# Separate completion semaphores for the key-projection tiles, with the shared tile-evacuation counters renumbered

A Trainium2 kernel in raw Bass, reviewed for correctness before it was run.

## The reference

~~~python
import jax, jax.numpy as jnp
from jax import lax
import numpy as np
D_MODEL = 1024
BATCH = 1
SEQ = 512
DEPTH = 2
DEC_BATCH = 8
DEC_SEQ = 16
PAST_LEN = 1024
CHUNK = 64
N_META = 16
Q_BLOCK = 128
EPS = 1e-6
MLA_HEADS = 8
QK_NOPE = 64
QK_ROPE = 32
V_HEAD = 64
Q_LORA = 256
KV_LORA = 128
ROPE_THETA = 10000.0
HG_HEADS = 4
HG_DK = 128
HG_DV = 128
D_FF = 2816
CONV_W = 3
MLA_WIDTH = MLA_HEADS * V_HEAD
HG_KW = HG_HEADS * HG_DK
HG_WIDTH = HG_HEADS * HG_DV
MIX_WIDTH = MLA_WIDTH + HG_WIDTH
IN_WIDTH = Q_LORA + KV_LORA + QK_ROPE + 2 * HG_KW + 2 * HG_WIDTH
kernel_name = 'hymba_mla_hgrn2_convglu_stream_step'
def rmsnorm(x, w):
    xf = x.astype(jnp.float32)
    y = xf * lax.rsqrt(jnp.mean(xf * xf, axis=-1, keepdims=True) + EPS)
    return (y * w.astype(jnp.float32)).astype(x.dtype)
def rope(x, pos):
    half = QK_ROPE // 2
    inv = ROPE_THETA ** (-jnp.arange(half, dtype=jnp.float32) / half)
    ang = pos.astype(jnp.float32)[:, None] * inv
    ang = ang.reshape((ang.shape[0],) + (1,) * (x.ndim - 3) + (half,))
    cos, sin = jnp.cos(ang), jnp.sin(ang)
    xf = x.astype(jnp.float32)
    x1, x2 = xf[..., :half], xf[..., half:]
    return jnp.concatenate([x1 * cos - x2 * sin, x1 * sin + x2 * cos], axis=-1).astype(x.dtype)
def split_in(z):
    sizes = (Q_LORA, KV_LORA, QK_ROPE, HG_KW, HG_KW, HG_WIDTH, HG_WIDTH)
    outs, off = [], 0
    for s in sizes:
        outs.append(z[..., off:off + s])
        off += s
    return outs
def mla_core(q_lat, q_pe, kv_lat, k_pe, q_pos, k_pos):
    scale = (QK_NOPE + QK_ROPE) ** -0.5
    s = (jnp.einsum('bthr,bsr->bhts', q_lat, kv_lat)
         + jnp.einsum('bthp,bsp->bhts', q_pe, k_pe)).astype(jnp.float32) * scale
    allowed = (q_pos // CHUNK)[:, None] >= (k_pos // CHUNK)[None, :]
    s = jnp.where(allowed[None, None], s, -jnp.inf)
    p = jax.nn.softmax(s, axis=-1).astype(kv_lat.dtype)
    return jnp.einsum('bhts,bsr->bthr', p, kv_lat)
def mla_prompt(q_lat, q_pe, kv_lat, k_pe, pos):
    L = q_lat.shape[1]
    outs = []
    for start in range(0, L, Q_BLOCK):
        stop = min(start + Q_BLOCK, L)
        last_chunk = (stop - 1 - N_META) // CHUNK
        kmax = min(L, N_META + (last_chunk + 1) * CHUNK)
        outs.append(mla_core(q_lat[:, start:stop], q_pe[:, start:stop], kv_lat[:, :kmax],
                             k_pe[:, :kmax], pos[start:stop], pos[:kmax]))
    return jnp.concatenate(outs, axis=1)
def hgrn_chunk(S, q, gl, k, v):
    C = q.shape[1]
    G = jnp.cumsum(gl, axis=1)
    G_last = G[:, -1]
    o_inter = jnp.einsum('bthk,bhkv->bthv', q * jnp.exp(G), S)
    tri = jnp.tril(jnp.ones((C, C), dtype=bool))
    diff = G[:, :, None] - G[:, None, :]
    decay = jnp.exp(jnp.where(tri[None, :, :, None, None], diff, -jnp.inf))
    A = jnp.einsum('bthk,btshk,bshk->bhts', q, decay, k)
    o = o_inter + jnp.einsum('bhts,bshv->bthv', A, v)
    S_new = jnp.exp(G_last)[..., None] * S + jnp.einsum('bshk,bshv->bhkv', k * jnp.exp(G_last[:, None] - G), v)
    return S_new, o
def hgrn2(hq, hf, hi, hg, lb, gain, S0, is_prompt):
    B, T, _ = hq.shape
    f32 = jnp.float32
    q = jax.nn.silu(hq.astype(f32)).reshape(B, T, HG_HEADS, HG_DK)
    zf = hf.astype(f32).reshape(B, T, HG_HEADS, HG_DK)
    lbh = lb.reshape(HG_HEADS, HG_DK)
    f = lbh + (1.0 - lbh) * jax.nn.sigmoid(zf)
    gl = jnp.log(f)
    k = (1.0 - lbh) * jax.nn.sigmoid(-zf)
    v = hi.astype(f32).reshape(B, T, HG_HEADS, HG_DV)
    S0 = S0.astype(f32)
    if is_prompt:
        n_pad = (-T) % CHUNK
        n_chunks = (T + n_pad) // CHUNK
        def to_chunks(a):
            a = jnp.pad(a, ((0, 0), (n_pad, 0), (0, 0), (0, 0)))
            return a.reshape(B, n_chunks, CHUNK, HG_HEADS, a.shape[-1]).swapaxes(0, 1)
        def step(S, xs):
            return hgrn_chunk(S, *xs)
        S_new, o = lax.scan(step, S0, (to_chunks(q), to_chunks(gl), to_chunks(k), to_chunks(v)))
        o = o.swapaxes(0, 1).reshape(B, n_chunks * CHUNK, HG_HEADS, HG_DV)[:, n_pad:]
    else:
        S_new, o = hgrn_chunk(S0, q, gl, k, v)
    o = rmsnorm(o, gain) * jax.nn.silu(hg.astype(f32).reshape(B, T, HG_HEADS, HG_DV))
    return o.reshape(B, T, HG_WIDTH).astype(hq.dtype), S_new
def token_mixers(h, pos, p, lb, kv_past, pe_past, past_pos, S0, is_prompt):
    B, T, _ = h.shape
    c_q, c_kv, k_pe, hq, hf, hi, hg = split_in(h @ p['w_in'])
    q = (rmsnorm(c_q, p['q_norm']) @ p['w_uq']).reshape(B, T, MLA_HEADS, QK_NOPE + QK_ROPE)
    q_nope = q[..., :QK_NOPE]
    q_pe = rope(q[..., QK_NOPE:], pos)
    kv_lat = rmsnorm(c_kv, p['kv_norm'])
    k_pe = rope(k_pe, pos)
    q_lat = jnp.einsum('bthd,rhd->bthr', q_nope, p['w_uk'])
    if is_prompt:
        o_lat = mla_prompt(q_lat, q_pe, kv_lat, k_pe, pos)
    else:
        o_lat = mla_core(q_lat, q_pe,
                         jnp.concatenate([kv_past.astype(kv_lat.dtype), kv_lat], axis=1),
                         jnp.concatenate([pe_past.astype(k_pe.dtype), k_pe], axis=1),
                         pos, jnp.concatenate([past_pos, pos]))
    o_a = jnp.einsum('bthr,rhd->bthd', o_lat, p['w_uv']).reshape(B, T, MLA_WIDTH)
    o_b, S_new = hgrn2(hq, hf, hi, hg, lb, p['hg_out_norm'], S0, is_prompt)
    y = jnp.concatenate([o_a, o_b], axis=-1) @ p['w_out']
    return y, kv_lat, k_pe, S_new
def conv_ffn(h, p, buf):
    u = h @ p['w_ffn_up']
    a, v = u[..., :D_FF], u[..., D_FF:]
    T = a.shape[1]
    ext = jnp.concatenate([buf.astype(a.dtype), a], axis=1)
    w = p['ffn_conv_w']
    c = p['ffn_conv_b'] + sum(ext[:, j:j + T] * w[j] for j in range(CONV_W))
    out = (jax.nn.silu(c) * v) @ p['w_ffn_down']
    return out, ext[:, -(CONV_W - 1):]
def layer(x, pos, p, lb, kv_past, pe_past, past_pos, S0, conv_buf, is_prompt):
    h = rmsnorm(x, p['norm_mix_pre'])
    mix, kv_lat, k_pe, S_new = token_mixers(h, pos, p, lb, kv_past, pe_past, past_pos, S0, is_prompt)
    x = x + rmsnorm(mix, p['norm_mix_post'])
    h = rmsnorm(x, p['norm_ffn_pre'])
    f, buf = conv_ffn(h, p, conv_buf)
    x = x + rmsnorm(f, p['norm_ffn_post'])
    return x, kv_lat, k_pe, S_new, buf
def setup_inputs(seed: int = 0) -> dict:
    key = jax.random.key(seed)
    ks = jax.random.split(key, 26)
    f32 = jnp.float32
    def nrm(k, shape, scale=1.0):
        return jax.random.normal(k, shape, f32) * scale
    def gain(k, shape):
        return 1.0 + 0.05 * jax.random.normal(k, shape, f32)
    return {
        'x_prompt': nrm(ks[0], (BATCH, SEQ, D_MODEL)),
        'x_sample': nrm(ks[1], (DEC_BATCH, DEC_SEQ, D_MODEL)),
        'cache_kv_latent': nrm(ks[2], (DEPTH, DEC_BATCH, PAST_LEN, KV_LORA)),
        'cache_k_rope': nrm(ks[3], (DEPTH, DEC_BATCH, PAST_LEN, QK_ROPE)),
        'state_hgrn': nrm(ks[4], (DEPTH, DEC_BATCH, HG_HEADS, HG_DK, HG_DV), 0.5),
        'state_ffn_conv': nrm(ks[5], (DEPTH, DEC_BATCH, CONV_W - 1, D_FF)),
        'meta_tokens': nrm(ks[6], (N_META, D_MODEL)),
        'w_in': nrm(ks[7], (DEPTH, D_MODEL, IN_WIDTH), D_MODEL ** -0.5),
        'norm_mix_pre': gain(ks[8], (DEPTH, D_MODEL)),
        'norm_mix_post': gain(ks[9], (DEPTH, D_MODEL)),
        'q_norm': gain(ks[10], (DEPTH, Q_LORA)),
        'kv_norm': gain(ks[11], (DEPTH, KV_LORA)),
        'w_uq': nrm(ks[12], (DEPTH, Q_LORA, MLA_HEADS * (QK_NOPE + QK_ROPE)), Q_LORA ** -0.5),
        'w_uk': nrm(ks[13], (DEPTH, KV_LORA, MLA_HEADS, QK_NOPE), KV_LORA ** -0.5),
        'w_uv': nrm(ks[14], (DEPTH, KV_LORA, MLA_HEADS, V_HEAD), KV_LORA ** -0.5),
        'hg_lower_bounds': 1.0 + 0.1 * jax.random.normal(ks[15], (DEPTH, HG_KW), f32),
        'hg_out_norm': gain(ks[16], (DEPTH, HG_DV)),
        'w_out': nrm(ks[17], (DEPTH, MIX_WIDTH, D_MODEL), MIX_WIDTH ** -0.5),
        'norm_ffn_pre': gain(ks[18], (DEPTH, D_MODEL)),
        'norm_ffn_post': gain(ks[19], (DEPTH, D_MODEL)),
        'w_ffn_up': nrm(ks[20], (DEPTH, D_MODEL, 2 * D_FF), D_MODEL ** -0.5),
        'ffn_conv_w': nrm(ks[21], (DEPTH, CONV_W, D_FF), CONV_W ** -0.5),
        'ffn_conv_b': nrm(ks[22], (DEPTH, D_FF), 0.01),
        'w_ffn_down': nrm(ks[23], (DEPTH, D_FF, D_MODEL), D_FF ** -0.5),
        'final_norm': gain(ks[24], (D_MODEL,)),
    }
def reference(x_prompt, x_sample, cache_kv_latent, cache_k_rope, state_hgrn, state_ffn_conv,
              meta_tokens, w_in, norm_mix_pre, norm_mix_post, q_norm, kv_norm, w_uq, w_uk, w_uv,
              hg_lower_bounds, hg_out_norm, w_out, norm_ffn_pre, norm_ffn_post, w_ffn_up,
              ffn_conv_w, ffn_conv_b, w_ffn_down, final_norm):
    lb_sm = jax.nn.softmax(hg_lower_bounds.astype(jnp.float32), axis=0)
    lb_all = jnp.cumsum(lb_sm, axis=0) - lb_sm[0]
    B = x_prompt.shape[0]
    Bs, Ts = x_sample.shape[0], x_sample.shape[1]
    meta = jnp.broadcast_to(meta_tokens.astype(x_prompt.dtype)[None], (B, N_META, D_MODEL))
    xp = jnp.concatenate([meta, x_prompt], axis=1)
    pos_p = jnp.arange(xp.shape[1], dtype=jnp.int32) - N_META
    past_pos = jnp.arange(cache_kv_latent.shape[2], dtype=jnp.int32)
    pos_s = cache_kv_latent.shape[2] + jnp.arange(Ts, dtype=jnp.int32)
    xs = x_sample
    p_kv, p_pe, p_S, p_buf = [], [], [], []
    s_kv, s_pe, s_S, s_buf = [], [], [], []
    for l in range(DEPTH):
        p = {'w_in': w_in[l], 'norm_mix_pre': norm_mix_pre[l], 'norm_mix_post': norm_mix_post[l],
             'q_norm': q_norm[l], 'kv_norm': kv_norm[l], 'w_uq': w_uq[l], 'w_uk': w_uk[l],
             'w_uv': w_uv[l], 'hg_out_norm': hg_out_norm[l], 'w_out': w_out[l],
             'norm_ffn_pre': norm_ffn_pre[l], 'norm_ffn_post': norm_ffn_post[l],
             'w_ffn_up': w_ffn_up[l], 'ffn_conv_w': ffn_conv_w[l], 'ffn_conv_b': ffn_conv_b[l],
             'w_ffn_down': w_ffn_down[l]}
        S0_p = jnp.zeros((B, HG_HEADS, HG_DK, HG_DV), jnp.float32)
        buf0_p = jnp.zeros((B, CONV_W - 1, D_FF), xp.dtype)
        xp, kv, pe, S, buf = layer(xp, pos_p, p, lb_all[l], None, None, None, S0_p, buf0_p, True)
        p_kv.append(kv); p_pe.append(pe); p_S.append(S); p_buf.append(buf)
        xs, kv, pe, S, buf = layer(xs, pos_s, p, lb_all[l], cache_kv_latent[l], cache_k_rope[l],
                                   past_pos, state_hgrn[l], state_ffn_conv[l], False)
        s_kv.append(kv); s_pe.append(pe); s_S.append(S); s_buf.append(buf)
    y_prompt = rmsnorm(xp[:, N_META:], final_norm)
    y_sample = rmsnorm(xs, final_norm)
    return (y_prompt, y_sample,
            jnp.stack(p_kv), jnp.stack(p_pe), jnp.stack(p_S), jnp.stack(p_buf),
            jnp.stack(s_kv), jnp.stack(s_pe), jnp.stack(s_S), jnp.stack(s_buf))
_drawn_inputs = setup_inputs
def setup_inputs(seed=0):
    import zlib
    import numpy as np
    out = dict(_drawn_inputs(seed))
    spreads = {}
    factors = {'q_norm': 4.356, 'ffn_conv_b': 6.862}
    for name, (base, spread) in spreads.items():
        noise = np.random.default_rng([zlib.crc32(name.encode()), seed]).standard_normal(out[name].shape)
        drawn = base * np.exp(spread * noise) if base else spread * noise
        out[name] = __import__('jax').numpy.asarray(drawn.astype(out[name].dtype))
    for name, factor in factors.items():
        out[name] = (out[name] * factor).astype(out[name].dtype)
    return out
~~~

## The kernel before

This version failed with a semaphore race:

~~~text
SemaphoreRace: Activation (I-15043) increments semaphore 126:evac0 from 14 to 15 and is not ordered after DVE (I-18942)'s wait for it >= 14, which can be met by DVE (I-18938) (incremented it to 14) and also by this update: on hardware the wait may pass after either.
~~~

Parts that the change does not touch are left out, as marked.

~~~python
from contextlib import ExitStack
import numpy as np
import concourse.bass as bass
from concourse import mybir
F32 = mybir.dt.float32
F32R = mybir.dt.float32r
U8 = mybir.dt.uint8
BF16 = mybir.dt.bfloat16
ALU = mybir.AluOpType
ACT = mybir.ActivationFunctionType
AX_X = mybir.AxisListType.X
P = 128
D = 1024
KD = D // P
DEPTH = 2
META = 16
SEQ = 512
DB, DT = 8, 16
SAMP = DB * DT
PT = META + SEQ
T = PT + SAMP
HALF = T // 2
PAST = 1024
PC = PAST // P
CH = 64
HM, NOPE, ROPE, VH = 8, 64, 32, 64
QL, KL = 256, 128
HG = 4
FF = 2816
KF = FF // P
FH = KF // 2
EPS = 1e-6
SCALE = float(NOPE + ROPE) ** -0.5
BIG = float(2.0 ** 100)
EXT = PT + 2 + DB * (DT + 2)
LEVELS = [64, 32, 16, 8, 4, 2, 1, 0]
MASK_AT = [0, 64, 128, 192, 520, 848, 1176, 1504, 1648]
W_PIECE = 1024
N_IN, N_UQ, N_OUT, N_UP, N_DOWN = 20, 2, KD, 2 * FH, FH
PIECES = N_IN + N_UQ + N_OUT + 2 * (N_UP + N_DOWN)
P_UQ = N_IN
P_OUT = P_UQ + N_UQ
P_UP = [P_OUT + N_OUT, P_OUT + N_OUT + N_UP + N_DOWN]
P_DOWN = [p + N_UP for p in P_UP]
RAW, SPL = 2, 3
T_HG = 0
T_LAT = T_HG + 4 * HG
T_UQ = T_LAT + 4
Q_ORDER = [0, 1, 2, 3, 6, 7, 5, 4]
T_UK = T_UQ + HM
T_OUT = T_UK + HM // 2
T_UP = [T_OUT + KD, T_OUT + KD + 2 * FH + KD]
T_DOWN = [t + 2 * FH for t in T_UP]
TILES = T_DOWN[1] + KD
C_MIXPRE, C_MIXPOST, C_FFNPRE, C_FFNPOST = 0, 8, 16, 24
C_QN, C_KVN, C_HGN, C_LB0, C_LB1, C_FIN, C_CB, C_CW = 32, 34, 35, 36, 40, 44, 52, 74
NCOL = C_CW + 3 * KF
def build(nc, a):
    ctx = ExitStack()
    sems = {}
    def sb(stack, name, shape, dt=F32):
        return stack.enter_context(nc.sbuf_tensor(name, shape, dt))
    with ctx:
        def S(name):
            if name not in sems:
                sems[name] = ctx.enter_context(nc.semaphore(name))
            return sems[name]
        X = sb(ctx, "X", [P, KD, T])
        Y = sb(ctx, "Y", [P, KD, T])
# ... lines 70 to 89 left out
        R = sb(ctx, "R", [P, T])
# ... lines 91 to 102 left out
        DE = sb(hg, "DE", [P, 2, T])
        Z = sb(hg, "Z", [P, 2, T])
# ... lines 105 to 115 left out
        KT = sb(pr, "KT", [P, HM, PT])
# ... lines 117 to 127 left out
        OL = sb(sa, "OL", [P, HM, SAMP])
# ... lines 129 to 148 left out
        def pb(name):
            return ctx.enter_context(nc.psum_tensor(name, [P, 1024], F32))
        G = [pb("G0"), pb("G1")]
        WA, WB = pb("WA"), pb("WB")
        def PS(tt):
            i = tt % TILES
            return WB if i in (2, T_OUT + KD - 3, T_UP[0] + 2) else WA if i in (3, T_UK, T_UP[0] + 3) else \
                G[1] if T_UK + 1 < i < T_OUT else G[0] if i == T_UK + 1 else G[tt % 2]
        def halves(ps, n=HALF, p0=0, p1=P):
            return ps[p0:p1, :].rearrange("p (a n) -> p a n", a=2)[:, :, 0:n]
        def two(ap, n=HALF):
            return ap.rearrange("p (a n) -> p a n", n=n)
        def samples(ap, w=DT):
            return ap.rearrange("p (b t) -> p b t", t=w)
        NORM_SQ = [0, 1, 1, 1, 2, 1, 1, KD, 0, KD]
        N_NORM = len(NORM_SQ)
        N_MIXPRE, N_CQ, N_CKV, N_MIXPOST, N_FFNPRE, N_FFNPOST = 0, 4, 5, 7, 8, 9
        N_HG = [1, 2, 3, 6]
        def squares(n):
            l, i = divmod(n, N_NORM)
            return l * sum(NORM_SQ) + sum(NORM_SQ[:i])
        def by_pe(n):
            return n % N_NORM not in (N_MIXPOST, N_FFNPOST)
        adder = []
        for n in range(DEPTH * N_NORM + 1):
            for _ in range(NORM_SQ[n % N_NORM]):
                name = "sq_summed" if by_pe(n) else "sq_added"
                adder.append((name, sum(x[0] == name for x in adder) + 1))
        def sums(n):
            return sum(not by_pe(i) for i in range(n))
        def sq_free(c):
            return adder[c - 2]
        LV = len(LEVELS)
        SPLITS = 4 * KD + 2
        def slot_use(tt):
            return tt // 2 + 1
        def stored(p):
            return p + 4 if p < T_LAT else p - T_LAT if p < N_IN else p
        def piece_end(g):
            l, p = divmod(g, PIECES)
            if p < N_IN:
                return "tile", l * TILES + p + 1
            if p < P_OUT:
                return "tile", l * TILES + T_UQ + 4 * (p - P_UQ) + 4
            if p < P_UP[0]:
                return "tile", l * TILES + T_OUT + p - P_OUT + 1
            for hf in range(2):
                if P_UP[hf] <= p < P_DOWN[hf]:
                    return "tile", l * TILES + T_UP[hf] + p - P_UP[hf] + 1
                if P_DOWN[hf] <= p < P_DOWN[hf] + N_DOWN:
                    i = p - P_DOWN[hf]
                    if i == N_DOWN - 1:
                        return "tile", l * TILES + T_DOWN[hf] + KD
                    return "w_mid", (2 * l + hf) * (N_DOWN - 1) + i + 1
        def down_ends(hf):
            ends = [((8 * i + 7, 0), (0, i)) for i in range(N_DOWN - 1 - 2 * hf)]
            ends += [((FH * n + FH - 1, 1), (n, None)) for n in range(KD - 2 * hf)]
            return [e for _, e in sorted(ends)]
        UNITS = [(h, j) for h in range(HM) for j in range(4)]
        NU = len(UNITS)
        def Pp(h, j):
            n, flat = unit_keys(j), tmp[:, :, :].rearrange("p a n -> p (a n)")
            if h % 2 == 0:
                return Pp_[:, (0, 144, 416, 816)[j]:(0, 144, 416, 816)[j] + n]
            c = (0, 1024, 144, 1344)[j]
            return (R2, flat, R2, Pp_)[j][:, c:c + n]
        def P_scores(j):
            c, n = (0, 144, 528, 0)[j], unit_keys(j)
            return (G[0] if j < 2 else WA)[:, c:c + n]
        P_OUT_AT = (0, 512, 1024, 896)
# ... lines 219 to 231 left out
        N_CONST = 5
        def inner(n):
            l, i = divmod(n, N_NORM)
            return (N_MIXPOST - 1) * l + i - 1
        def cols_of(x):
# ... lines 237 to 282 left out
        def _(pool):
# ... lines 284 to 292 left out
            def add_rotated(l, i):
                tt, h = l * TILES + T_UQ + i, Q_ORDER[i]
                pool.wait_ge(S(f"evac{tt % 2}"), slot_use(tt))
                pool.tensor_tensor(Y[64:96, h, :], Y[64:96, h, :], tmp[64:96, i % 2, :], ALU.add)\
                    .then_inc(S("rotated"), 1)
                pool.wait_ge(S("rotated"), l * HM + i + 1)
            def split_out(l, heads):
                pool.wait_ge(S("tile"), l * TILES + T_UQ)
                for h in heads:
                    n = l * HG + h
# ... lines 303 to 315 left out
            for l in range(DEPTH):
# ... lines 317 to 324 left out
                for i in range(4):
                    x, r = i // 2, i % 2
                    if l or i:
                        pool.wait_ge(S("qpe"), 4 * l + i)
                    pool.tensor_copy((acc, R)[x][64 + 32 * r:96 + 32 * r, 0:512].rearrange("p (b h t) -> p h b t", h=HM, t=DT),
                                           Y[64:96, :, PT + 64 * x:PT + 64 * x + 64].rearrange("p h (b t) -> p h b t", t=DT))\
                        .then_inc(S("qpe"), 1)
                pool.wait_ge(S("qpe"), 4 * l + 4)
                normalize(l)
                split_out(l, range(HG))
        @block.tensor
        def _(pe):
            def mm(out, lhsT, rhs, start=True, stop=True):
                return pe.matmul(out, lhsT, rhs, start=start, stop=stop, skip_group_check=True)
            def tr(out, in_):
                n = in_.shape[0]
                return pe.transpose(out, in_, ident[0:n, 0:n])
            def norm_sum(n, ps):
                sem, c = adder[squares(n + 1) - 1]
                pe.wait_ge(S(sem), c)
                mm(bank(ps, 1), ones[:, :], acc[:, cols_of(1)]).then_inc(S("ssum"), 1)
            def norm_sum_a(done, ps):
                pe.wait_ge(S("acc_a"), done)
                mm(bank(ps, 0), ones[:, :], acc[:, cols_of(0)]).then_inc(S("ssum_a"), 1)
            def square_half(i, x, k):
                pe.wait_ge(S("sqh"), 2 * KD * i + KD * x + k + 1)
                mm(bank(WA, x), ones[:, :], sq[:, k % 2, cols_of(x)], k == 0, k == KD - 1).then_inc(S("sqh_summed"), 1)
            def square_sum(n, k, ps=WA):
                c = squares(n) + k
                if k == 0:
                    pe.wait_ge(S("rstd"), n)
                pe.wait_ge(S("sq"), c + 1)
                for x in range(2):
                    m = mm(ps[:, 512 * x:512 * x + HALF], ones[:, :], sq[:, c % 2, HALF * x:HALF * x + HALF],
                           k == 0, k == NORM_SQ[n % N_NORM] - 1)
                m.then_inc(S("sq_summed"), 1)
            def tile_free(tt):
                last = tt - 1
                while last >= 0 and PS(last) is not PS(tt):
                    last -= 1
                if last >= 0 and (PS(tt) is G[0] or PS(tt) is G[1]):
                    pe.wait_ge(S(f"evac{last % 2}"), slot_use(last))
            def tile(tt, chunks, rh, rl, ready=None, part=None, after=None):
                lo, hi = part or (0, len(chunks))
                if lo == 0:
                    tile_free(tt)
                for i in range(lo, hi):
                    g, c, k = chunks[i]
                    pe.wait_ge(S("w_split"), g + 1)
                    if ready is not None:
                        ready(k)
                    wh, wl = whi[:, g % SPL, c:c + P], wlo[:, g % SPL, c:c + P]
                    last = i == len(chunks) - 1
                    for x in range(2):
                        o = bank(PS(tt), x)
                        cs = slice(HALF * x, HALF * x + HALF)
                        mm(o, wl, rh[:, k, cs], i == 0, False)
                        mm(o, wh, rh[:, k, cs], False, False)
                        m = mm(o, wh, rl[:, k, cs], False, last)
                    if last:
                        m.then_inc(S("tile"), 1)
                    if c + P == W_PIECE and len(chunks) == FH and not last:
                        m.then_inc(S("w_mid"), 1)
                    if after is not None:
                        after(k)
            def in_tile(l, i, part=None, ready=None, after=None):
                g = l * PIECES + i
                tile(l * TILES + i, [(g, k * P, k) for k in range(KD)], Hh, Hl, ready, part, after)
            def half_tile(tt, chunks, rh, rl, x, part, done):
                for i in range(*part):
                    g, c, k = chunks[i]
                    pe.wait_ge(S("w_split"), g + 1)
                    wh, wl = whi[:, g % SPL, c:c + P], wlo[:, g % SPL, c:c + P]
                    o, last = bank(PS(tt), x), i == len(chunks) - 1
                    mm(o, wl, rh[:, k, cols_of(x)], i == 0, False)
                    mm(o, wh, rh[:, k, cols_of(x)], False, False)
                    m = mm(o, wh, rl[:, k, cols_of(x)], False, last)
                    if last and done:
                        m.then_inc(S(done), 1)
                    if x and c + P == W_PIECE and len(chunks) == FH and not last:
                        m.then_inc(S("w_mid"), 1)
            def last_tiles(tt, chunks, rh, rl, done):
# ... lines 407 to 415 left out
            def first_two(tt, g, base, i, halves_free, between):
                for x in range(2):
                    if x:
                        tile_free(tt)
                        tile_free(tt + 1)
                    elif halves_free:
                        pe.wait_ge(S(halves_free[0]), halves_free[1])
                    for k in range(KD):
# ... lines 424 to 434 left out
            def level(l, h, lv):
# ... lines 436 to 442 left out
                if n >= 2:
                    pe.wait_ge(S("A_taken"), n - 1)
                if lv < 2 and (l or h):
                    pe.wait_ge(S("o_taken"), l * HG + h)
                bank = 512 * (lv % 2)
# ... lines 448 to 467 left out
            def turns(l, h):
                n = l * HG + h
                tv = l * TILES + T_HG + 4 * h
                pe.wait_ge(S(f"evac{tv % 2}"), slot_use(tv))
                pe.wait_ge(S("A_taken"), (n + 1) * LV)
                to_tokens(WA, hv(h)).then_inc(S("v_turned"), 1)
# ... lines 474 to 505 left out
            def meta_scores(l):
                for h in range(HM):
                    e = mm(G[0][0:META, 512 + META * h:512 + META * h + META], Y[0:100, h, 0:META], KT[0:100, h, 0:META])
                e.then_inc(S("meta_scores"), 1)
            def prompt_scores(l, h):
                for group in ((0, 1), (3, 2)):
                    if h:
                        pe.wait_ge(S("exp"), l * NU + 4 * (h - 1) + max(group) + 1)
                    for j in group:
                        n, ps = unit_keys(j), P_scores(j)
                        for c in range(0, n, 512):
                            w = min(n, c + 512)
                            e = mm(ps[:, c:w], Y[0:100, h, META + P * j:META + P * j + P], KT[0:100, h, c:w])
                    e.then_inc(S("scores"), 1)
            def meta_turn(l):
# ... lines 521 to 562 left out
            def sample_scores(l, b, part=None):
# ... lines 564 to 569 left out
                ps = (WA, G[0])[b % 2]
                xs = range(2) if part is None else (part,)
                for x in xs:
                    mm(ps[:, 512 * x:512 * x + 512], ql[:, P * b:P * b + P], ckT[:, b % 2, 512 * x:512 * x + 512], True, False)
# ... lines 574 to 601 left out
            for l in range(DEPTH):
                g0, t0, n0 = l * PIECES, l * TILES, l * N_NORM
                def sum_ffn_out(x, k):
                    if l and not x and k == 5:
                        norm_sum(n0 - N_NORM + N_FFNPOST, WA)
                first_two(t0, g0, l * SPLITS, 2 * l, ("y2a", 2 * l) if l else None, sum_ffn_out)
# ... lines 608 to 616 left out
                def fill(h, u):
                    if h + 1 == HG and u >= 8:
                        queries(u - 8)
                    else:
# ... lines 621 to 635 left out
                        square_sum(n0 + N_CQ, 1, WB)
                    level(l, h, 3)
                    fill(h, 4)
                    fill(h, 5)
                    level(l, h, 4)
                    fill(h, 6)
                    fill(h, 7)
                    if h + 1 == HG:
                        square_sum(n0 + N_CKV, 0, WB)
                    level(l, h, 5)
                    fill(h, 8)
                    level(l, h, 6)
                    fill(h, 9)
                    level(l, h, 7)
                    fill(h, 10)
                    fill(h, 11)
                    turns(l, h)
                    fill(h, 12)
                    state_sums(l, h)
                    fill(h, 13)
                    head_out(l, h)
                    fill(h, 14)
                fill(HG - 1, 15)
                pe.wait_ge(S("wA_in"), 16 * (l + 1))
                pe.wait_ge(S("kvn"), l + 1)
                def keys(p):
                    tt = t0 + T_UK + p
                    tile_free(tt)
                    for x in range(2):
                        e = mm(PS(tt)[:, 512 * x:512 * x + PT // 2], wA[:, P * p:P * p + P],
                               kvn[:, PT // 2 * x:PT // 2 * x + PT // 2])
                    e.then_inc(S("tile"), 1)
                def keys_taken(p):
                    tt = t0 + T_UK + p
                    pe.wait_ge(S(f"evac{tt % 2}"), slot_use(tt))
                def values(i):
                    cs = slice(META + P * i, META + P * i + P) if i < 4 else slice(0, META)
                    if i == 0:
                        pe.wait_ge(S("rstd"), n0 + N_HG[HG - 1] + 1)
                    elif i >= 2:
                        pe.wait_ge(S("vt"), 5 * l + i - 1)
                    c = 512 * (i % 2)
                    mm(WB[0:P if i < 4 else META, c:c + 512], kvn[:, cs], wA[:, 512:1024]).then_inc(S("values"), 1)
                pe.wait_ge(S("o_taken"), l * HG + HG)
                keys(0)
                keys(1)
                pe.wait_ge(S("s0_new"), l * HG + HG)
                square_sum(n0 + N_HG[HG - 1], 0, WB)
                keys(2)
                pe.wait_ge(S("maskrows"), 48 * (l + 1))
                keys_taken(0)
                keys_taken(1)
                prompt_scores(l, 0)
                values(0)
                values(1)
                keys(3)
                values(2)
                values(3)
                prompt_scores(l, 1)
                pe.wait_ge(S("rotated"), HM * (l + 1))
                pe.wait_ge(S("q_nope"), HM * (l + 1))
                keys_taken(2)
                keys_taken(3)
                meta_scores(l)
                values(4)
                pe.wait_ge(S("wB_in"), 16 * (l + 1))
                tile_free(t0 + T_OUT + 1)
                for h in range(HM):
                    e = mm(G[1][:, P * h:P * h + P], cpe[0:NOPE, 0, P * h:P * h + P], Y[0:NOPE, h, PT:T])
# ... lines 705 to 709 left out
                def out_tile(n, part=None):
                    tile(t0 + T_OUT + n, [(g0 + P_OUT + n, k * P, k) for k in (4, 5, 6, 7, 0, 1, 2, 3)], Hh, Hl,
                         lambda k: pe.wait_ge(S("oas_taken"), l + 1) if k < 4 else pe.wait_ge(S("ob_split"), HG * (l + 1)),
                         part)
# ... lines 714 to 749 left out
                for n in range(2, KD - 3):
                    out_tile(n)
                last_tiles(t0 + T_OUT + KD - 3, [[(g0 + P_OUT + n, k * P, k) for k in (4, 5, 6, 7, 0, 1, 2, 3)]
                                               for n in range(KD - 3, KD)], Hh, Hl, 5 * l + 3)
                def sum_mix_out(x, k):
                    if not x and k == 4:
                        norm_sum(n0 + N_MIXPOST, WA)
                first_two(t0 + T_UP[0], g0 + P_UP[0], l * SPLITS + 2 * KD + 2, 2 * l + 1, ("evac_a", 3 * l + 3), sum_mix_out)
                for hf in range(2):
                    for i in range(2 * FH):
                        if not hf and i == 3:
                            pe.wait_ge(S("rstd"), n0 + N_FFNPRE + 1)
                        if hf or i >= 3:
                            tile(t0 + T_UP[hf] + i, [(g0 + P_UP[hf] + i, k * P, k) for k in range(KD)], Hh, Hl)
                    def down(n):
# ... lines 765 to 769 left out
            for x in range(2):
                for k in range(KD):
                    square_half(2 * DEPTH, x, k)
                    if not x and k == 5:
                        norm_sum(DEPTH * N_NORM - 1, WA)
        @block.scalar
        def _(act):
            count, last = {}, []
            def did(ins, name, at=None):
                count[name] = at or count.get(name, 0) + 1
                last[:] = [name]
                ins.then_inc(S(name), 1)
            def prev():
                if last:
                    act.wait_ge(S(last[0]), count[last[0]])
            def f(*args, **kw):
                prev()
# ... lines 787 to 802 left out
            def rstd(n, ps, width, dst):
                act.wait_ge(S("sq_summed"), adder[squares(n + 1) - 1][1])
                if inner(n):
                    act.wait_ge(S("R2_used"), inner(n))
                step(f(two(dst[:, :]), halves(ps), ACT.Ln, scale=1.0 / width, bias=eps[:, 0:1]))
                did(f(dst[:, :], dst[:, :], ACT.Exp, scale=-0.5), "rstd")
            def rstd_half(x, last):
                step(f(R[:, cols_of(x)], bank(WA, x), ACT.Ln, scale=1.0 / D, bias=eps[:, 0:1]))
                did(f(R[:, cols_of(x)], R[:, cols_of(x)], ACT.Exp, scale=-0.5), last)
            def rstd_post_a(r):
                act.wait_ge(S("ssum_a"), r)
# ... lines 814 to 827 left out
            def split_xh(l, i, c_w, x, k):
                did(f(Hh[:, k, cols_of(x)], X[:, k, cols_of(x)], ACT.Copy, scale=cols[:, l, c_w + k:c_w + k + 1]), "hh")
                square_xh(i, x, k)
            def hi_part(n, dst, src):
                act.wait_ge(S("hf"), n + 1)
                did(f(dst, src, ACT.Copy), "hh")
            def take(tt, dst, src=None, func=ACT.Copy, **kw):
                act.wait_ge(S("tile"), tt + 1)
                return f(dst, halves(G[tt % 2]) if src is None else src, func, **kw)
            def evac(tt, ins):
                did(ins, f"evac{tt % 2}", slot_use(tt))
            def w_high(l, p):
                g = l * PIECES + p
# ... lines 841 to 843 left out
                if g >= SPL:
                    act.wait_ge(S(piece_end(g - SPL)[0]), piece_end(g - SPL)[1])
                did(f(whi[:, g % SPL, :], wraw[:, g % RAW, :], ACT.Copy), "w_hi")
            for l in range(DEPTH):
                t0, n0 = l * TILES, l * N_NORM
                if l == 0:
                    act.wait_ge(S("lbd"), 1)
# ... lines 851 to 853 left out
                    for x in range(2):
                        for k in range(KD):
                            act.wait_ge(S(f"x{x}_in{k}"), 16)
                            split_xh(l, 0, C_MIXPRE, x, k)
                            if not x and k in (0, 4):
                                w_high(0, 1 + k // 4)
                w_high(l, SPL)
# ... lines 861 to 864 left out
                def gates(h):
                    n, th = l * HG + h, t0 + T_HG + 4 * h
                    act.wait_ge(S(f"evac{(th + 2) % 2}"), slot_use(th + 2))
                    act.wait_ge(S(f"evac{(th + 3) % 2}"), slot_use(th + 3))
                    if n:
                        act.wait_ge(S("gated"), 2 * n)
# ... lines 871 to 876 left out
                def q_nope(i):
                    tt, h = t0 + T_UQ + i, Q_ORDER[i]
                    act.wait_ge(S("tile"), tt + 1)
                    did(f(two(Y[0:64, h, :]), halves(G[tt % 2], p1=64), ACT.Copy, scale=SCALE), "q_nope")
                def exp_level(h, lv):
                    act.wait_ge(S("D"), (l * HG + h) * LV + lv + 1)
# ... lines 883 to 891 left out
                def latent_square(n, k, i, src):
                    act.wait_ge(S(f"evac{(t0 + T_LAT + i) % 2}"), slot_use(t0 + T_LAT + i))
                    square_x(n, k, src)
                for i in range(1, 4):
# ... lines 896 to 899 left out
                for h in range(HG):
# ... lines 901 to 934 left out
                    act.wait_ge(S("v_turned"), n + 1)
                    did(f(vtok[:, 0:640], WA[:, 0:640], ACT.Copy), "act")
                    did(f(vtok[0:META, 640:768], WA[0:META, 640:768], ACT.Copy), "act")
                    for x in range(2):
                        did(f(Z[:, 1, P * x:P * x + P], WA[:, 512:640], ACT.Copy, scale=ind[:, x:x + 1]),
                            "tok" if x else "act")
                    act.wait_ge(S("k_turned"), n + 1)
                    did(f(ktok[:, 0:640], WB[:, 0:640], ACT.Copy), "act")
                    did(f(ktok[0:META, 640:768], WB[0:META, 640:768], ACT.Copy), "tok")
                    if not end:
                        exp_level(h + 1, 0)
                    else:
                        q_nope(4)
                        q_nope(5)
                    act.wait_ge(S("o"), n + 1)
                    if end:
                        act.wait_ge(S("dec"), n + 1)
                        act.dma_start(KT[64:96, :, :], kpe[64:96, 0:PT].rearrange("p (a n) -> p a n", a=1)
                                      .broadcast_to([ROPE, HM, PT])).then_inc(S("maskrows"), 16)
                        act.dma_start(KT[96:100, :, :], a["krows"]).then_inc(S("maskrows"), 16)
                        act.dma_start(Y[96:100, :, :], a["qrows"]).then_inc(S("maskrows"), 16)
                    act.dma_start(a["o_pst"][l, h], st[:, 4, :]).then_inc(S("pst_out"), 16)
                    c = squares(n0 + N_HG[h])
                    if c >= 2:
                        act.wait_ge(S(sq_free(c)[0]), sq_free(c)[1])
                    did(f(sq[:, c % 2, META:PT], WA[:, 0:512], ACT.Square), "act")
                    did(f(sq[:, c % 2, 0:META], WA[:, 512:512 + META], ACT.Square), "act")
                    did(f(sq[:, c % 2, PT:T], WA[:, 640:640 + SAMP], ACT.Square), "sq")
                q_nope(6)
                q_nope(7)
                def take_keys(p):
                    tt = t0 + T_UK + p
                    act.wait_ge(S("tile"), tt + 1)
                    did(f(two(KT[0:64, 2 * p, :], PT // 2), halves(PS(tt), PT // 2, 0, 64), ACT.Copy), "act")
                    evac(tt, f(two(KT[0:64, 2 * p + 1, :], PT // 2), halves(PS(tt), PT // 2, 64, P), ACT.Copy))
                take_keys(0)
                take_keys(1)
                act.wait_ge(S("o_taken"), l * HG + HG)
                act.dma_start(cpe[0:NOPE, 0, :], a["wB"][l]).then_inc(S("wB_in"), 16)
                normed(HG - 1)
                act.dma_start(a["o_kv"][l], kvn[:, :]).then_inc(S("out"), 16)
                act.dma_start(a["o_kpe"][l], kpe[64:96, :]).then_inc(S("out"), 16)
                take_keys(2)
                def exp_units(h):
                    for j in range(4):
                        act.wait_ge(S("max"), l * NU + 4 * h + (2 if j < 2 else 4))
                        if h >= 2:
                            act.wait_ge(S("turned"), l * NU + 4 * (h - 1))
                        m = mx[:, 4 * (h % 2) + j, :]
                        did(f(Pp(h, j), P_scores(j), ACT.Exp, bias=m[:, 0:1], accum_out=m[:, 1:2]), "exp")
                def take_turned(h):
                    for i, (ps, dst) in enumerate(((WB[:, 0:512], Pt[:, 0:512]), (WB[:, 512:1024], Pt[:, 512:1024]),
                                                   (G[1][:, 0:256], Pt[:, 1024:1280]),
                                                   (G[1][0:META, 512:1024], pt_meta))):
                        act.wait_ge(S("turned"), l * NU + 4 * h + i + 1)
                        if h and not i:
                            act.wait_ge(S("oa"), l * HM + h)
                        did(f(dst, ps, ACT.Copy), "Pt")
                        if 1 <= h < 5 and i == 2:
                            did(f(s_new[:, 2 * DT * (h - 1):2 * DT * h], G[1][:, 256:256 + 2 * DT], ACT.Copy), "new_taken")
                def sample_exp(b):
                    sl = b % 2
                    act.wait_ge(S("s_max"), l * DB + b + 1)
                    if b >= 2:
                        act.wait_ge(S("s_turned"), 3 * (l * DB + b - 1))
                    step(f(Ps[:, sl, 0:PAST], (WA, G[0])[sl][:, :], ACT.Exp,
                           bias=ms[:, sl, 3:4], accum_out=ms[:, sl, 4:5]))
                    did(f(Ps[:, sl, PAST:PAST + DT], s_new[:, DT * b:DT * b + DT], ACT.Exp,
# ... lines 1003 to 1009 left out
                act.wait_ge(S("ql_ps"), 2 * l + 2)
                did(f(ntok, WB[0:DT, :], ACT.Copy), "ntok")
                take_turned(0)
                act.wait_ge(S("meta_turned"), l + 1)
                did(f(pt_mm, G[0][0:META, 512:512 + P], ACT.Copy), "meta_Pt")
                act.wait_ge(S("pst_out"), 16 * HG * (l + 1))
                act.wait_ge(S("sst_out0"), 16 * 2 * (l + 1))
# ... lines 1017 to 1032 left out
                for b in range(1, DB + 1):
                    if b < DB:
                        sample_exp(b)
                    if b >= 1:
                        v = b - 1
                        for x in range(2):
                            act.wait_ge(S("s_turned"), 3 * (l * DB + v) + x + 1)
                            if v and not x:
                                act.wait_ge(S("s_oa"), l * DB + v)
                            did(f(Pts[:, 512 * x:512 * x + 512], G[1][:, 512 * x:512 * x + 512], ACT.Copy), "s_Pt")
                        act.wait_ge(S("s_turned"), 3 * (l * DB + v + 1))
                        act.wait_ge(S("s_Pt"), 3 * (l * DB + v) + 2)
                        did(f(Pts[0:DT, 8 * P:9 * P], WB[0:DT, 0:P], ACT.Copy), "s_Pt")
                act.wait_ge(S("out"), 32 * (l + 1))
                def out_square(n, sl, name):
                    c, tt = squares(n0 + N_MIXPOST) + n, t0 + T_OUT + n
                    did(f(two(sq[:, c % 2, :])[:, sl, :], halves(PS(tt))[:, sl, :], ACT.Square), name)
                def out_copy(n, sl, name):
                    tt = t0 + T_OUT + n
                    did(f(two(Y[:, n, :])[:, sl, :], halves(PS(tt))[:, sl, :], ACT.Copy,
                          scale=cols[:, l, C_MIXPOST + n:C_MIXPOST + n + 1]), name, None if name == "evac_a" else slot_use(tt))
                A, B, AB = slice(0, 1), slice(1, 2), slice(0, 2)
                for n in range(KD - 3):
                    tt = t0 + T_OUT + n
                    c = squares(n0 + N_MIXPOST) + n
                    act.wait_ge(S("tile"), tt + 1)
                    act.wait_ge(S(sq_free(c)[0]), sq_free(c)[1])
                    out_square(n, AB, "sq")
                    out_copy(n, AB, f"evac{tt % 2}")
                    w_high(l, SPL + P_OUT + n)
                for n in range(KD - 3, KD):
# ... lines 1064 to 1072 left out
                def out_b(n):
                    tt, c = t0 + T_OUT + n, squares(n0 + N_MIXPOST) + n
                    act.wait_ge(S("tile"), tt + 1)
                    if n == KD - 1:
                        act.wait_ge(S(sq_free(c)[0]), sq_free(c)[1])
                    out_square(n, B, "sq")
                    out_copy(n, B, f"evac{tt % 2}")
                out_b(KD - 3)
                for x in range(2):
                    for k in range(KD):
                        act.wait_ge(S("x"), 4 * KD * l + KD * x + k + 1)
                        split_xh(l, 2 * l + 1, C_FFNPRE, x, k)
                        if not x and k == 0:
                            w_high(l, P_UP[0])
                        if not x and k == 1:
                            out_b(KD - 2)
                            w_high(l, P_UP[0] + 1)
                        if not x and k == 3:
                            out_b(KD - 1)
                            w_high(l, P_UP[0] + 2)
                        if not x and k == 5:
                            rstd_post_b(2 * l + 1)
                act.dma_start(cst[:, :], a["cst"][l]).then_inc(S("cst_in"), 16)
                w_high(l, P_UP[0] + 3)
                rstd_pre(2 * l + 1)
                for hf in range(2):
                    for i in range(FH + 1):
                        ff_ = l * KF + hf * FH + i
                        if hf or i:
                            w_high(l, P_UP[hf] + 2 * i + 2)
                        if i >= 1:
                            act.wait_ge(S("gv"), ff_)
                            if hf and i == 1:
                                act.wait_ge(S("tile"), t0 + T_DOWN[0] + KD)
                            did(f(gh[:, i - 1, :], tmp[:, (ff_ - 1) % 2, :], ACT.Copy), "gh")
                        if i < FH:
                            if hf or i:
                                w_high(l, P_UP[hf] + 2 * i + 3)
                            act.wait_ge(S("conv"), ff_ + 1)
# ... lines 1112 to 1116 left out
                    for n, i in down_ends(hf):
                        tt = t0 + T_DOWN[hf] + n
                        if i is not None:
                            w_high(l, P_DOWN[hf] + i + SPL)
                        elif hf == 0:
# ... lines 1122 to 1175 left out
        def _(dve):
# ... lines 1177 to 1181 left out
            def prev():
                if last:
                    dve.wait_ge(S(last[0]), count[last[0]])
            def op(kind):
                def go(*args, **kw):
# ... lines 1187 to 1194 left out
            def step(ins):
                did(ins, "dve")
            def evac(tt, ins):
                did(ins, f"evac{tt % 2}", slot_use(tt))
            step(fill(eps[:, :], EPS))
# ... lines 1200 to 1283 left out
            for l in range(DEPTH):
# ... lines 1285 to 1568 left out
                dve.wait_ge(S("rstd"), n0 + N_MIXPOST + 1)
                dve.wait_ge(S(f"evac{(t0 + T_OUT + KD - 1) % 2}"), slot_use(t0 + T_OUT + KD - 1))
                residual(1, 0)
                residual(1, 1)
# ... lines 1573 to 1684 left out
def layouts(x):
# ... lines 1686 to 1735 left out
    pos = np.concatenate([np.arange(PT) - META, PAST + np.tile(np.arange(DT), DB)]).astype(f)
# ... lines 1737 to 1757 left out
CONV = 3
OUTS = {
# ... lines 1760 to 1762 left out
def kernel(**inputs):
# ... lines 1764 to 1767 left out
    aps = {n[3:]: nc.dram_tensor(n, v.shape, mybir.dt.from_np(v.dtype), kind="ExternalInput").ap() for n, v in arrays.items()}
    for n, shape in OUTS.items():
        aps[n] = nc.dram_tensor(n, shape, F32, kind="ExternalOutput").ap()
# ... lines 1771 to 1785 left out
~~~

## The change

The four key-projection tiles of each layer sit in PSUM regions that do not follow the even/odd alternation of the other tiles, so their evacuation by the Scalar engine is not ordered with the Vector engine's evacuation of the last query tiles. The change gives each key tile its own semaphore, `keys0` to `keys3`, incremented once per layer by the Scalar engine alone. `slot_use` drops the key tiles from the `evac0`/`evac1` numbering. `tile_free` and `keys_taken` wait on the new semaphores wherever the earlier owner of a PSUM region is a key tile.

~~~diff
--- before.py
+++ after.py
@@ -180,9 +180,10 @@
             return adder[c - 2]
         LV = len(LEVELS)
         SPLITS = 4 * KD + 2
         def slot_use(tt):
-            return tt // 2 + 1
+            l, i = divmod(tt, TILES)
+            return tt // 2 + 1 - 2 * (l + (i >= T_OUT))
         def stored(p):
             return p + 4 if p < T_LAT else p - T_LAT if p < N_IN else p
         def piece_end(g):
             l, p = divmod(g, PIECES)
@@ -361,9 +362,12 @@
             def tile_free(tt):
                 last = tt - 1
                 while last >= 0 and PS(last) is not PS(tt):
                     last -= 1
-                if last >= 0 and (PS(tt) is G[0] or PS(tt) is G[1]):
+                l, i = divmod(last, TILES)
+                if last >= 0 and T_UK <= i < T_OUT:
+                    pe.wait_ge(S(f"keys{i - T_UK}"), l + 1)
+                elif last >= 0 and (PS(tt) is G[0] or PS(tt) is G[1]):
                     pe.wait_ge(S(f"evac{last % 2}"), slot_use(last))
             def tile(tt, chunks, rh, rl, ready=None, part=None, after=None):
                 lo, hi = part or (0, len(chunks))
                 if lo == 0:
@@ -665,10 +669,9 @@
                         e = mm(PS(tt)[:, 512 * x:512 * x + PT // 2], wA[:, P * p:P * p + P],
                                kvn[:, PT // 2 * x:PT // 2 * x + PT // 2])
                     e.then_inc(S("tile"), 1)
                 def keys_taken(p):
-                    tt = t0 + T_UK + p
-                    pe.wait_ge(S(f"evac{tt % 2}"), slot_use(tt))
+                    pe.wait_ge(S(f"keys{p}"), l + 1)
                 def values(i):
                     cs = slice(META + P * i, META + P * i + P) if i < 4 else slice(0, META)
                     if i == 0:
                         pe.wait_ge(S("rstd"), n0 + N_HG[HG - 1] + 1)
@@ -965,9 +968,9 @@
                 def take_keys(p):
                     tt = t0 + T_UK + p
                     act.wait_ge(S("tile"), tt + 1)
                     did(f(two(KT[0:64, 2 * p, :], PT // 2), halves(PS(tt), PT // 2, 0, 64), ACT.Copy), "act")
-                    evac(tt, f(two(KT[0:64, 2 * p + 1, :], PT // 2), halves(PS(tt), PT // 2, 64, P), ACT.Copy))
+                    did(f(two(KT[0:64, 2 * p + 1, :], PT // 2), halves(PS(tt), PT // 2, 64, P), ACT.Copy), f"keys{p}")
                 take_keys(0)
                 take_keys(1)
                 act.wait_ge(S("o_taken"), l * HG + HG)
                 act.dma_start(cpe[0:NOPE, 0, :], a["wB"][l]).then_inc(S("wB_in"), 16)
~~~

## The check

The check is the build for the chip, then a run in the instruction-level simulator with its race detector on. The run must end, and the outputs must be finite and agree with the reference within bounds. The ways it can end:

A. it passes
B. a data race: two accesses to the same memory (SBUF, PSUM or DRAM) that nothing orders, a PSUM bank conflict among them
C. a semaphore race: a wait that different increments can meet, or an increment or clear that is not ordered with a wait and can change what the wait sees
D. deadlock or hang: instructions wait on each other for ever, whether the build finds the cycle, the simulator stops, or the run times out
E. NaN or inf turns up in an output or on the way
F. wrong values: finite, but they differ from the reference by more than the check allows
G. a read of memory that was never written or still holds another tile's data, or an access out of bounds
H. the build refuses the kernel: no space, an operand or instruction that the hardware rules do not allow, or a check of the builder such as low-precision accumulation
I. the chip stops the program with an error

## The review, before the run

**Constants.** T_LAT=16, T_UQ=20, T_UK=28, T_OUT=32, T_UP=[40,70], T_DOWN=[62,92], TILES=100. Key tiles are 28 to 31, two per parity. `PS` puts 28 in WA, 29 in G[0], and 30 and 31 in G[1].

**The reported race.** Tile 26 takes `evac0` to 14 on DVE. Tile 28 lies in WA, so `tile_free` makes keys(0) wait for no evacuation. ACT's increment for tile 28 was therefore unordered with DVE's.
- `evac1` had the same hole. Tile 29 lies in G[0] and waits for tile 26, not for tile 27, whose increment is on `evac1`.
- Taking all four key tiles off both counters closes both holes.

**Renumbering.** In layer 0, `evac0` counts tiles 0..26 (14 increments) and 32..98 (34), which is 48.
- `slot_use(26)=14`, `slot_use(32)=17-2=15`, `slot_use(98)=50-2=48`, `slot_use(100)=51-2=49`.
- `slot_use(126)=64-2=62` and `slot_use(132)=67-4=63`. There is no gap or repeat.
- Odd tiles match: 27 gives 14 and 33 gives 15.
- ACT's and DVE's `did(..., slot_use(tt))` stay equal to the real values. `tile` still counts key tiles, so `piece_end` is unaffected.

**New semaphores.** Only `take_keys` on ACT increments `keys{p}`, once per layer; every visible wait asks for `l + 1`. ACT's `prev()` asks for its own count, 1 then 2. The second increment follows PE's layer-1 `keys(p)`, which in PE program order follows every layer-0 wait on that semaphore. No wait can be met by two unordered increments.

**tile_free.**
- Tile 31 follows 30 and waits for `keys2`.
- Tile 32 (G[0]) follows 29 and waits for `keys1`.
- Tile 33 (G[1]) follows 31 and waits for `keys3`; the explicit `tile_free(t0 + T_OUT + 1)` before the latent-query matmuls does the same.
- Tile 43 (WA) now waits for `keys0`, long since met.
- With `last = -1`, divmod gives i=99 and the guard holds. `l, i` are locals and do not disturb the enclosing loop.

**Ordering formerly carried by evac.** An `evac0` wait on an output tile used to imply the key tiles were copied. ACT still copies keys earlier in its own stream, and every `f` calls `prev()`, so this holds transitively. `keys_taken(0)` and `(1)` precede `prompt_scores(l, 0)`, which overwrites WA and G[0]. `keys_taken(2)` and `(3)` precede later heads.

**Next cross-engine handover.** Tiles 26 and 27 (DVE) now hand over to 32 and 33 (ACT). Before ACT counts tile 32 it has waited for `max`, which should follow DVE's query evacuation. Pool's evac waits reach PE through `rotated >= HM * (l + 1)`. Tiles 38 and 39 hand over to 40 and 41 through `tile_free`. Tiles 42 and 43 in WB and WA depend on one engine evacuating each parity there.

**PSUM reuse around keys.** keys(1) and keys(2) overwrite banks from which ACT's `q_nope(6)` and `q_nope(7)` read rows 0..63, while the wait names only the evac semaphore. The old run reached `evac0` = 14, so keys(1) was released without a reported memory conflict. This suggests the evac or query code already covers `q_nope`.

**Deadlock.** The new waits need the same ACT copies as before, or fewer, so no new cycle appears. Four more semaphores should fit within the 256 on the core, of which some are reserved.

**Numerics, shapes and initialisation.** These are untouched.

**Least trusted.** The DVE stretch out of view deserves the least trust. A direct wait there on a key tile's `slot_use` would now be met by an output tile's increment. The old run also stopped in layer 0, so later phases and layer 1 have not been shown free of a similar race.

Chances: A 0.65, B 0.08, C 0.15, D 0.04, E 0.01, F 0.04, G 0.01, H 0.015, I 0.005.

Forecast: A

## The result

The version failed with a data race.

~~~text
RaceCondition: Single-core race (core 0)
WRITE(tmp) without proper synchronization with prior op READ(tmp) which is Pool instruction #18, but this WRITE is only synchronized with Pool instructions through #16.
Prior Instruction I-591 :  PL TensorTensor wait:S[evac1]>=14 out=[dt.float32@Y_set+338496:[[5248, 32], [1, 656]]] in=[dt.float32@Y_set+338496:[[5248, 32], [1, 656]], dt.float32@tmp_set+84624:[[1312, 32], [1, 656]]] op=AluOpType.add  update:S[rotated]++1
Current Instruction I-15093 : ACT Activation wait:S[exp]>=5 out=[dt.float32@tmp_set+1024:[[1312, 128], [1, 272]], dt.float32@mx_set+21:[[32, 128], [1, 1]]] in=[dt.float32@G0_set+144:[[1024, 128], [1, 272]], dt.float32@mx_set+20:[[32, 128], [1, 1]], 1, 0] func=ActivationFunctionType.Exp  update:S[exp]++1
~~~

## The repair

A later version passed the same check. Against the failing version:

~~~diff
--- before.py
+++ after.py
@@ -688,20 +688,20 @@
                 pe.wait_ge(S("maskrows"), 48 * (l + 1))
                 keys_taken(0)
                 keys_taken(1)
                 prompt_scores(l, 0)
                 values(0)
                 values(1)
                 keys(3)
                 values(2)
                 values(3)
+                pe.wait_ge(S("rotated"), HM * (l + 1))
                 prompt_scores(l, 1)
-                pe.wait_ge(S("rotated"), HM * (l + 1))
                 pe.wait_ge(S("q_nope"), HM * (l + 1))
                 keys_taken(2)
                 keys_taken(3)
                 meta_scores(l)
                 values(4)
                 pe.wait_ge(S("wB_in"), 16 * (l + 1))
                 tile_free(t0 + T_OUT + 1)
                 for h in range(HM):
                     e = mm(G[1][:, P * h:P * h + P], cpe[0:NOPE, 0, P * h:P * h + P], Y[0:NOPE, h, PT:T])
~~~

## Why

**The two accesses.** The reader is the last `add_rotated` of layer 0.
- Its wait is `evac1` >= 14, and `slot_use(27)` = 27 // 2 + 1 = 14, so tt is 27 and i is 7.
- Its operand starts at `tmp_set+84624` = 64 * 1312 + 656, which is `tmp[64:96, 1, :]`, matching `tmp[64:96, i % 2, :]`.
- Its Y offset 338496 = 64 * 5248 + 4 * 656 gives head 4, which is `Q_ORDER[7]`.

The writer is an ACT exponential in `exp_units`.
- `wait:S[exp]>=5` is the wait of `prev()`, so this is the sixth exponential. Each head issues four, so it is layer 0, h = 1, j = 1.
- For odd h, `Pp` ends in `return (R2, flat, R2, Pp_)[j][:, c:c + n]`. For j = 1 this picks `flat`, a view of `tmp`, at c = 1024 with 272 columns, exactly the `out` in the message.

Pool reads flat columns 656 to 1311 on partitions 64 to 95. ACT writes 1024 to 1295 on all partitions, so the two overlap. The exponentials of head 0 write only `Pp_` and `mx`, and h = 1, j = 0 writes `R2`, so h = 1, j = 1 is the first exponential of this phase to write `tmp`.

**Why nothing orders them.** The add itself signals its end through `rotated` alone, which goes from 7 to 8. In `exp_units` ACT waits for `max`, which stands for scores made by PE. On PE the line `pe.wait_ge(S("rotated"), HM * (l + 1))` stands after `prompt_scores(l, 1)`. PE can therefore issue the scores of head 1, and ACT can exponentiate them into `tmp`, while the eighth add has not finished. Waits on `evac1` or the key tiles prove that DVE or ACT emptied PSUM. They say nothing about Pool's later read. The checker found ACT ordered only through Pool instruction #16. What supplies that order lies in lines left out.

**Relation to the change.** None of the changed lines touches `tmp` or `rotated`. The removed `keys_taken` waits named `evac` counters, whose visible increments come from ACT and DVE, never Pool. The misplaced wait was already in the version before. That run reported its semaphore race at the ACT increment of `evac0` to 15, and `take_keys` precedes `exp_units` on ACT. The data race was thus very probably present and hidden behind the first error. That the old version would show it is not run.

**The repair.** It moves one line, placing the `rotated` wait before `prompt_scores(l, 1)`. The order becomes:
1. Pool's eighth add raises `rotated` to 8.
2. PE passes the wait and issues the scores of head 1.
3. DVE forms the maxima.
4. ACT passes `max` and writes `tmp`.

The link from `scores` to `max` is in DVE lines left out, and the passing run supports it. This is a true ordering of the write behind the read, so it cures the fault and does not only silence the check. It also covers later odd heads, which follow on PE. In layer 1 the same line asks for 16.

The wait closes no cycle that the lines printed show, and the passing run supports this. PE has already issued query tiles 20 to 27 by then, and the waits printed in `add_rotated` name only the evacuations of those tiles and Pool's own adds.

The `q_nope` wait keeps its place after `prompt_scores(l, 1)` and has no part in the cure. The semaphores `keys0` to `keys3` and the new `slot_use` are unchanged in the version that passed, so they were not at fault.

**Not settled.** The evidence does not show how Pool instructions are numbered, nor how far apart in time the two accesses were in the simulator.

## On a chip

Yes in principle: if ACT's exponentials landed before Pool had read those columns, the rotated query rows of head 4 would be wrong for token columns 368 to 639, with nothing in the lines shown to signal it. The code shows no order between the two, and the Trainium skill's page "Trainium Architecture — The Big Picture" says engines run independently and that unsynchronised access to the same memory is a real hazard. PE's `keys(2)` already waits for the evacuation that releases Pool's last add, so Pool probably has a head start. How long it is, and whether a chip would ever lose the race, is not known.

## The review in hindsight

The semaphore arithmetic for the changed lines was right, and the version that passed keeps those lines.

The review did name the wait that matters: "Pool's evac waits reach PE through `rotated >= HM * (l + 1)`." For the handover to tiles 32 and 33 that step holds, since the wait precedes the output tiles on PE. The miss is that the position of the wait was not checked against the reuse of `tmp`. In the code it follows `prompt_scores(l, 1)`, so it protects nothing that PE starts in the scores of heads 0 and 1.

The review also made no entry for `tmp`. `add_rotated` reads `tmp[64:96, i % 2, :]`, and `Pp` sends the j = 1 unit of every odd head to `flat`, the same buffer. Asking which wait separates those two lines would have led to `rotated` and then to its place in the PE stream, all in printed code. Lines left out could still have held another order, so this would have been a strong suspicion and not a proof.

The review put least trust in the DVE lines out of view, while the fault lay in visible Pool, PE and ACT lines. Its remark that later phases "have not been shown free of a similar race" was sound. The old run had stopped at a key tile, so that run had not cleared the ACT instructions after it. That remark deserved more than 0.08 on B.

## What to carry to other kernels

When a change cures the error that stopped a run, treat the code just after that point as unchecked and review it as if new. For each scratch buffer that a later phase borrows, find the last reader of the earlier phase, name what orders the borrowing behind it, such as a wait on the semaphore that reader raises, and check that it stands before the instruction that starts the borrowing. A wait that proves a PSUM tile was evacuated does not prove that a third engine has finished with the SBUF copy.
